# A change to a kernel

A Trainium2 kernel in raw Bass. Each change is traced through the code before it is run; then its result is given, and at the end why.

## The inputs

From the reference program:

~~~python
D_MODEL = 1024
BATCH = 1
SEQ = 512
DEPTH = 1
GRID_W = 64
NA_HEADS = 8
NA_HEAD_DIM = 64
NA_WIDTH = NA_HEADS * NA_HEAD_DIM
NA_KH_MAX = 8
NA_KW = 16
HY_WIDTH = 512
HY_ORDER = 2
HY_SHORT_K = 3
HY_EMB_DIM = 33
HY_FILTER_HIDDEN = 64
HY_FAST_DECAY_PCT = 0.3
HY_SLOW_DECAY_PCT = 1.5
HY_DECAY_TARGET = 1e-2
N_DIR = 2
N_BRANCH = 2
D_FF = 2816
QKV_COLS = 3 * NA_WIDTH
HY_COLS = (HY_ORDER + 1) * HY_WIDTH
GATE_COLS = N_BRANCH * D_MODEL
IN_COLS = QKV_COLS + HY_COLS + GATE_COLS
DN_ALPHA = (2 * DEPTH) ** 0.25
DN_BETA = (8 * DEPTH) ** -0.25
LN_EPS = 1e-5
kernel_name = 'hybrid_na2d_hyena_macaron_deepnorm'
~~~

The reference program's inputs, by name, type and shape:

~~~text
x: float32 [1, 512, 1024]
ln1_g: float32 [1, 1024]
ln1_b: float32 [1, 1024]
ffn1_w1: float32 [1, 1024, 2816]
ffn1_w3: float32 [1, 1024, 2816]
ffn1_w2: float32 [1, 2816, 1024]
w_in: float32 [1, 1024, 5120]
b_gate: float32 [1, 2048]
na_rpb: float32 [1, 8, 15, 31]
hy_short_w: float32 [1, 3, 1536]
hy_short_b: float32 [1, 1536]
hy_filt_w1: float32 [1, 33, 64]
hy_filt_b1: float32 [1, 64]
hy_filt_w2: float32 [1, 64, 64]
hy_filt_b2: float32 [1, 64]
hy_filt_w3: float32 [1, 64, 2048]
hy_filt_b3: float32 [1, 2048]
hy_filt_freq: float32 [1, 64]
hy_bias: float32 [1, 2, 512]
w_pa: float32 [1, 512, 1024]
w_pb: float32 [1, 512, 1024]
w_out: float32 [1, 1024, 1024]
ln2_g: float32 [1, 1024]
ln2_b: float32 [1, 1024]
ffn2_w1: float32 [1, 1024, 2816]
ffn2_w3: float32 [1, 1024, 2816]
ffn2_w2: float32 [1, 2816, 1024]
ln3_g: float32 [1, 1024]
ln3_b: float32 [1, 1024]
~~~

## The kernel

This version passes the check below. Parts that the changes do not touch are left out, as marked.

~~~python
from contextlib import ExitStack
import numpy as np
import concourse.bass as bass
from concourse import mybir
F32 = mybir.dt.float32
F32R = mybir.dt.float32r
ALU = mybir.AluOpType
ACT = mybir.ActivationFunctionType
AX = mybir.AxisListType
P = 128
D_MODEL, SEQ, D_FF = 1024, 512, 2816
GRID_W, KW, KH = 64, 16, 8
ROWS = SEQ // GRID_W
HEADS, HEAD_DIM = 8, 64
HY_WIDTH, HY_ORDER, EMB, HID = 512, 2, 33, 64
DEPTH = 1
ALPHA = (2 * DEPTH) ** 0.25
LN_EPS = 1e-5
DT = D_MODEL // P
FT = D_FF // P
CT = HY_WIDTH // P
TT = SEQ // P
HALF = SEQ // 2
UP_W = DT * P
DOWN_K = FT // 2
DOWN_W = DOWN_K * P
SLOTS = 4
UP_UNITS, DOWN_UNITS = 2 * FT, 2 * DT
FFN_UNITS = UP_UNITS + DOWN_UNITS
FFN_SLOTS = UP_UNITS + 2 * DOWN_UNITS
U_HYENA, U_Q, U_K, U_V, U_MIX, U_OUT = 0, 3 * CT, 4 * CT, 5 * CT, 6 * CT, 6 * CT + 3 * DT
MIX_UNITS = U_OUT + DT
RESIDUAL_TILES = DT
C_LN = 0
C_GATE = C_LN + 6 * DT
C_SW = C_GATE + 2 * DT
C_SB = C_SW + 9 * CT
C_HB = C_SB + 3 * CT
N_PARAM = C_HB + HY_ORDER * CT
SEG = (KH - 1) * (2 * KW - 1) + 2 * KW
BLOCKS = GRID_W // KW
KEYS = 2 * P
MASKED = -1e30
MAGIC = 1.5 * 2 ** 23
TWO_PI_PARTS = (6.28125, 0.0019350051879882812, 3.019916050561733e-07)
class Steps:
    def __init__(self, eng, sem):
        self.eng, self.sem, self.n, self.turn, self.first = eng, sem, 0, None, 0
    def then(self, ins):
        ins.then_inc(self.sem, 1)
        self.n += 1
        self.eng.wait_ge(self.sem, self.n if self.turn is None else self.turn + self.n)
    def loop(self, i, per_turn):
        self.turn, self.first, self.per_turn = i * per_turn, self.n, per_turn
    def end(self, turns):
        assert self.n - self.first == self.per_turn, (self.n - self.first, self.per_turn)
        self.n = self.first + turns * self.per_turn
        self.turn = None
def build(nc, xT, params, up1, down1, mix_units, up2, down2, ident, dft, feat, filt1, filt2, filt_cols,
          filt3, decay, rpb_seg, na_mask, out):
    with ExitStack() as ctx:
        base = (nc.sbuf_base + 63) // 64 * 64
        KB = 1024
        def at(name, shape, dt, offset):
            return nc.alloc_sbuf_tensor_at(name, shape, dt, offset=base + offset)
        def sem(name):
            return ctx.enter_context(nc.semaphore(name))
# ... lines 68 to 72 left out
        fixed = 64 * KB + 2 * DOWN_W * 4
        par = at("par", [P, N_PARAM], F32, fixed)
        mean_of = at("mean_of", [P, P], F32, fixed + 512)
        eye = at("eye", [P, P], F32, fixed + 1024)
        u_pad = at("u_pad", [P, SEQ + 2], F32, fixed + 1536)
        kernel_scale = at("kernel_scale", [P, HY_ORDER, CT], F32, fixed + 1536 + 2112)
        w_f1 = at("w_f1", [EMB, HID], F32, fixed + 3712)
        w_f2 = at("w_f2", [HID, HID], F32, fixed + 3712 + 256)
        f_cols = at("f_cols", [HID, 3], F32, fixed + 3712 + 512)
        one = at("one", [P, 1], F32, fixed + 3712 + 544)
        R = fixed + 3712 + 576
        y = at("y", [P, DT, SEQ], F32, R)
        act_gate = [y[:, p, :] for p in range(2)]
        h_prod = [y[:, 2 + p, :] for p in range(2)]
        h_hi = at("h_hi", [P, FT, SEQ], F32R, R + 16 * KB)
        h_lo = at("h_lo", [P, FT, SEQ], F32R, R + 60 * KB)
        squares = at("squares", [P, 2, SEQ], F32, R + 104 * KB)
        rstd = at("rstd", [P, SEQ], F32, R + 108 * KB)
        y_sum = at("y_sum", [P, SEQ], F32, R + 110 * KB)
        shift = at("shift", [P, SEQ], F32, R + 112 * KB)
        square_sum = at("square_sum", [P, SEQ], F32, R + 114 * KB)
        mean_left = shift
        offset_sq = at("offset_sq", [P, SEQ], F32, R + 116 * KB)
        feat_sb = at("feat_sb", [EMB, SEQ], F32, R + 118 * KB)
        hid1 = at("hid1", [HID, SEQ], F32, R + 120 * KB)
        arg = at("arg", [HID, SEQ], F32, R + 122 * KB)
        hid = at("hid", [HID + 1, SEQ], F32, R + 124 * KB)
        turns = at("turns", [HID, SEQ], F32, R + 126 * KB)
        z0 = at("z0", [P, CT, SEQ], F32, R)
        z1 = at("z1", [P, CT, SEQ], F32, R + 8 * KB)
        part2 = at("part2", [P, CT, SEQ], F32, R + 16 * KB)
        parts = [z0, z1, part2]
# ... lines 105 to 134 left out
        probsT = at("probsT", [P, 2, 2 * KEYS], F32, R + 108 * KB)
        neg_max = at("neg_max", [P, HEADS, BLOCKS], F32, R + 75 * KB)
        row_sum = at("row_sum", [P, HEADS, BLOCKS], F32, R + 75 * KB + 128)
        row_inv = at("row_inv", [P, HEADS, BLOCKS], F32, R + 75 * KB + 256)
        m_hi = at("m_hi", [P, DT, SEQ], F32R, R + 48 * KB)
        m_lo = at("m_lo", [P, DT, SEQ], F32R, R + 64 * KB)
        gate_a = at("gate_a", [P, 2, SEQ], F32, R + 96 * KB)
        gate_b = at("gate_b", [P, 2, SEQ], F32, R + 100 * KB)
        ps = [ctx.enter_context(nc.psum_tensor(f"ps{n}", [P, SEQ], F32)) for n in range(8)]
        MEAN, VAR = ps[6], ps[7]
        raw_loaded = [sem("raw_loaded0"), sem("raw_loaded1")]
        x_loaded = [sem(f"x_loaded{n}") for n in range(4)]
        small_loaded, filt_loaded = sem("small_loaded"), sem("filt_loaded")
        mixer_loaded, na_loaded, stored = sem("mixer_loaded"), sem("na_loaded"), sem("stored")
        unit_hi, unit_lo, ring_freed = sem("unit_hi"), sem("unit_lo"), sem("ring_freed")
        mean_set = sem("mean_set")
        x_hi_ready, x_ready = sem("x_hi_ready"), sem("x_ready")
        up_freed, gate_ready = sem("up_freed"), sem("gate_ready")
        h_hi_ready, h_ready = sem("h_hi_ready"), sem("h_ready")
        res_freed = sem("res_freed")
        y_summed, shift_mm, shifted, c_summed = sem("y_summed"), sem("shift_mm"), sem("shifted"), sem("c_summed")
        squared, square_added, mean_ready, var_ready = (
            sem("squared"), sem("square_added"), sem("mean_ready"), sem("var_ready"))
        centred = sem("centred")
        offset_ready, var_eps, std_ready = sem("offset_ready"), sem("var_eps"), sem("std_ready")
        scaled, final_ready = sem("scaled"), sem("final_ready")
        dve_step, pool_step, act_step = sem("dve_step"), sem("pool_step"), sem("act_step")
        hid_mm, arg_ready, hid_ready, ones_row = sem("hid_mm"), sem("arg_ready"), sem("hid_ready"), sem("ones_row")
        dft_hi_ready, dft_ready = sem("dft_hi_ready"), sem("dft_ready")
        proj_freed, pad_ready, conv_ready = sem("proj_freed"), sem("pad_ready"), sem("conv_ready")
        w_f3_ready, filt_mm, taps_made, taps_hi_ready, taps_ready = (
            sem("w_f3_ready"), sem("filt_mm"), sem("taps_made"), sem("taps_hi_ready"), sem("taps_ready"))
        energy_ready, energy_mm, energy_eps, energy_std, scale_ready = (
            sem("energy_ready"), sem("energy_mm"), sem("energy_eps"), sem("energy_std"), sem("scale_ready"))
# ... lines 169 to 175 left out
        bias_ready, score_mm, scored, max_ready, exp_ready, prob_ready = (
            sem("bias_ready"), sem("score_mm"), sem("scored"), sem("max_ready"), sem("exp_ready"),
            sem("prob_ready"))
        pt_mm, pt_ready, pv_mm, ya_hi_ready, ya_ready = (
            sem("pt_mm"), sem("pt_ready"), sem("pv_mm"), sem("ya_hi_ready"), sem("ya_ready"))
        gates_ready, m_made, m_hi_ready, m_ready = (
            sem("gates_ready"), sem("m_made"), sem("m_hi_ready"), sem("m_ready"))
        SHIFT_TILES = 4
        SHIFT_AFTER = (6, 5, 6)
        UNIT0 = {"ffn1": 0, "mix": FFN_UNITS, "ffn2": FFN_UNITS + MIX_UNITS}
        SLOT0 = {"ffn1": 0, "mix": FFN_SLOTS, "ffn2": FFN_SLOTS + MIX_UNITS}
        def pad_of(n):
            return u_pad1 if n >= 8 and n % 2 == 0 else u_pad
        AHEAD = 3
        V_BANK = (0, 6, 7, 1)
        def used(phase, slots):
            return SLOTS + SLOT0[phase] + slots
        FILL = (((8,), (9,), (10, 11), (12, 13), (14,)),
                ((15,), (16,), (17, 18), (19, 20), (21,)))
# ... lines 195 to 197 left out
        def _(sp):
# ... lines 199 to 202 left out
            sp.dma_start(par[:], params).then_inc(small_loaded, 16)
            sp.dma_start(eye[:], ident).then_inc(small_loaded, 16)
            sp.dma_start(feat_sb[:], feat).then_inc(filt_loaded, 16)
            sp.dma_start(w_f1[:], filt1).then_inc(filt_loaded, 16)
            sp.dma_start(w_f2[:], filt2).then_inc(filt_loaded, 16)
            sp.dma_start(f_cols[:], filt_cols).then_inc(filt_loaded, 16)
            def units(src, width, n, first):
                with sp.Fori(0, n // 2) as i:
                    for s in range(2):
                        sp.wait_ge(unit_lo, i * 2 + (first + s - 1))
                        sp.dma_start(raw[:, s, 0:width], src[i * 2 + s]).then_inc(raw_loaded[s], 16)
            def ffn(up, down, u0):
                skip = 2 if u0 == 0 else 0
                units(up[skip:], UP_W, UP_UNITS - skip, u0 + skip)
                units(down, DOWN_W, DOWN_UNITS, u0 + UP_UNITS)
# ... lines 218 to 235 left out
        def _(pool):
            pool.sem_inc(ring_freed, SLOTS)
            def split(slot, width, raw_slot, unit):
                hi = ring_hi[:, slot * UP_W:slot * UP_W + width]
                lo = ring_lo[:, slot * UP_W:slot * UP_W + width]
                pool.wait_ge(unit_hi, unit + 1)
                pool.tensor_tensor(lo, raw[:, raw_slot, 0:width], hi.bitcast(F32), ALU.subtract
                                   ).then_inc(unit_lo, 1)
            def square_adds(n):
                for d in range(1, DT - 1):
                    pool.wait_ge(squared, n * DT + d + 1)
                    other = squares[:, 0, :] if d == 1 else square_sum[:]
                    if d > 1:
                        pool.wait_ge(square_added, n * (DT - 2) + d - 1)
                    pool.tensor_tensor(square_sum[:], other, squares[:, d % 2, :], ALU.add
                                       ).then_inc(square_added, 1)
            def centre(n):
                pool.wait_ge(offset_ready, 2 * n + 1)
                pool.wait_ge(squared, (n + 1) * DT)
                for d in range(DT // 2, DT):
                    pool.tensor_tensor(y[:, d, :], y[:, d, :], mean_left[:], ALU.subtract).then_inc(centred, 1)
            def up_units(n, unit0, first=0):
                with pool.Fori(first, n // SLOTS) as i:
                    for s in range(SLOTS):
                        split(s, UP_W, s % 2, i * SLOTS + (unit0 + s))
            def down_units(unit0):
                with pool.Fori(0, DOWN_UNITS // 2) as i:
                    for s in range(2):
                        split(2 * s, DOWN_W, s, i * 2 + (unit0 + s))
            split(0, UP_W, 0, 0)
            pool.wait_ge(unit_lo, 2)
            split(2, UP_W, 0, 2)
            split(3, UP_W, 1, 3)
# ... lines 269 to 273 left out
            def mix_lo(n):
                while mix_lo_done[0] <= n:
                    m = mix_lo_done[0]
                    split(m % SLOTS, UP_W, m % 2, u0 + m)
                    mix_lo_done[0] += 1
            def energy_tile(n):
                t, sq = n % TT, tap_sq[n % 2]
                pool.wait_ge(taps_hi_ready, 2 * n + 2)
                if t == 0 and n:
                    pool.wait_ge(energy_mm, 1)
                for way in range(2):
                    if t == 0 and way == 0:
                        continue
                    first = sq[:, 0, :] if t == 0 else energy[:]
                    if not (n == 0 and way == 1):
                        pool.wait_ge(energy_ready, 2 * n + way - 1 - (n // TT))
                    pool.tensor_tensor(energy[:], first, sq[:, way, :], ALU.add).then_inc(energy_ready, 1)
            def sin_terms(o, kt):
                zs = spec_z[:, kt, 1]
                if kt == 0:
                    pool.wait_ge(spec_freed, 12 + 4 * o)
                if o or kt:
                    pool.wait_ge(spec_made, 2 * (2 * o + kt))
                pool.tensor_tensor(prod[1][:], zs, spec_k[o][:, kt, 1], ALU.mult).then_inc(sin_products, 1)
                pool.tensor_tensor(zs, zs, spec_k[o][:, kt, 0], ALU.mult).then_inc(sin_products, 1)
            mix_lo(1)
            centre(0)
            mix_lo(3)
            pool.wait_ge(mixer_loaded, 48)
            pool.wait_ge(dft_hi_ready, 1)
            pool.tensor_tensor(dft_lo[:], dft_raw[:], dft_hi[:].bitcast(F32), ALU.subtract).then_inc(dft_ready, 1)
            for n, units in enumerate((1, 1, 2, 3, TT + 1, TT + 1, TT + 2, TT + 2)):
                mix_lo(AHEAD + units)
                energy_tile(n)
            mix_lo(AHEAD + FILL[0][2][0])
            for o in range(HY_ORDER):
# ... lines 310 to 312 left out
                mix_lo(AHEAD + (FILL[1][2][0] if o == 0 else 6 * CT - 3))
            pool.wait_ge(na_loaded, 32)
            pool.wait_ge(gated, 2 * CT)
            for h in range(HEADS):
                if h == 2:
                    mix_lo(U_MIX + 3)
                if h >= 2:
                    pool.wait_ge(scored, 2 * (h - 1))
                pos = 0
                for c0, cols in ((8, 8), (8, 8), (16, 16), (0, 16), (16, 16), (0, 16), (16, 8), (16, 8)):
# ... lines 323 to 341 left out
        def _(pe):
            def mm3(out_ps, lhs_hi, lhs_lo, rhs_hi, rhs_lo, start, stop, **kw):
                pe.matmul(out_ps, lhs_hi, rhs_hi, start=start, stop=False, **kw)
                pe.matmul(out_ps, lhs_hi, rhs_lo, start=False, stop=False, **kw)
                return pe.matmul(out_ps, lhs_lo, rhs_hi, start=False, stop=stop, **kw)
            def tile_of(slot, k):
                a = slot * UP_W + k * P
                return ring_hi[:, a:a + P], ring_lo[:, a:a + P]
            def unit_times(slot, out_ps, mov_hi, mov_lo, tiles=DT, first=0, start=True, stop=True):
                for k in range(tiles):
                    w_hi, w_lo = tile_of(slot, k + first)
                    last = mm3(out_ps, w_hi, w_lo, mov_hi(k), mov_lo(k), start and k == 0,
                               stop and k == tiles - 1)
                return last
            x_tile = (lambda k: x_hi[:, k, :], lambda k: x_lo[:, k, :])
            def first_pair(unit0, x_count):
                for k0 in range(0, DT, 2):
                    for s in range(2):
                        if k0 == 0:
                            pe.wait_ge(unit_lo, unit0 + s + 1)
                        for k in (k0, k0 + 1):
                            if s == 0:
                                pe.wait_ge(x_ready, x_count + k + 1)
                            w_hi, w_lo = tile_of(s, k)
                            last = mm3(ps[s][:], w_hi, w_lo, x_hi[:, k, :], x_lo[:, k, :], k == 0, k == DT - 1)
                        if k == DT - 1:
                            last.then_inc(ring_freed, 1)
            def ffn_up(f, unit0, x_count):
                def turn(i, parts_of_turn):
                    for s in parts_of_turn:
                        if s % 2 == 0:
                            pe.wait_ge(up_freed, i * 2 + (f * FT + s // 2 + 1))
                        pe.wait_ge(unit_lo, i * SLOTS + (unit0 + s + 1))
                        unit_times(s, ps[s][:], *x_tile).then_inc(ring_freed, 1)
                pe.wait_ge(up_freed, f * FT + 1)
                first_pair(unit0, x_count)
                turn(0, (2, 3))
                with pe.Fori(1, FT // 2) as i:
                    turn(i, range(SLOTS))
            def ffn_down(f, r0, unit0):
# ... lines 382 to 397 left out
                shift_sum(2 * f)
                if f == 0:
                    pe.wait_ge(hid_ready, 1)
                    pe.matmul(ps[7][0:HID, :], w_f2[:], hid1[:], start=True, stop=True).then_inc(hid_mm, 1)
                out_tile(DT - 2)
                out_tile(DT - 1)
            def shift_sum(n):
                pe.wait_ge(y_summed, n + 1)
                pe.matmul(MEAN[:], mean_of[:], y_sum[:], start=True, stop=True).then_inc(shift_mm, 1)
            def layer_norm(n):
                pe.wait_ge(c_summed, n + 1)
                pe.matmul(MEAN[:], mean_of[:], y_sum[:], start=True, stop=False)
                pe.wait_ge(square_added, (n + 1) * (DT - 2))
                pe.matmul(VAR[:], mean_of[:], square_sum[:], start=True, stop=False)
                pe.wait_ge(res_freed, 2 + (n + 1) * DT)
                pe.matmul(MEAN[:], mean_of[:], y[:, DT - 1, :], start=False, stop=True).then_inc(mean_ready, 1)
                pe.wait_ge(squared, (n + 1) * DT)
                pe.matmul(VAR[:], mean_of[:], squares[:, 1, :], start=False, stop=True).then_inc(var_ready, 1)
            pe.wait_ge(mean_set, 3)
            ffn_up(0, 0, 0)
            pe.wait_ge(filt_loaded, 64)
            pe.matmul(ps[7][0:HID, :], w_f1[:], feat_sb[:], start=True, stop=True).then_inc(hid_mm, 1)
            ffn_down(0, 0, UP_UNITS)
            layer_norm(0)
            u0 = UNIT0["mix"]
            def project(n):
                pe.wait_ge(proj_freed, n + 1)
                pe.wait_ge(unit_lo, u0 + n + 1)
                unit_times(n % SLOTS, ps[n % 2][:], *x_tile).then_inc(ring_freed, 1)
            def filter_tile(n):
                o, t = n // TT, n % TT
                if n >= 2:
                    pe.wait_ge(taps_made, n - 1)
                if n == TT:
                    pe.wait_ge(spec_freed, 4)
                tokens = hid[:, t * P:(t + 1) * P]
                for way in range(2):
                    col = (way * HY_ORDER + o) * HY_WIDTH
                    last = pe.matmul(ps[2 + 2 * (n % 2) + way][:], tokens, w_f3[:, col:col + HY_WIDTH],
                                     start=True, stop=True)
                last.then_inc(filt_mm, 1)
            def spectrum(v0, src):
                for kt in range(2):
                    for rs in range(2):
                        v = v0 + 2 * kt + rs
                        if v - v0 >= 2:
                            pe.wait_ge(spec_freed, v - 1)
                        for odd in range(2):
                            for t in range(2):
                                hi, lo = (w[:, 2 * rs + odd, t, kt * P:(kt + 1) * P] for w in (dft_hi, dft_lo))
                                s_hi, s_lo = src(rs, 2 * odd + t)
                                last = mm3(ps[2 + 2 * rs + odd][:], hi, lo, s_hi, s_lo, t == 0, t == 1)
                        last.then_inc(spec_mm, 1)
            taps = lambda rs, t: (taps_hi[:, rs, t, :], taps_lo[:, rs, t, :])
            z_of = lambda rs, t: (zy_hi[:, t, :], zy_lo[:, t, :])
            def energy_sum(o):
                pe.wait_ge(energy_ready, (2 * TT - 1) * (o + 1))
                for c in range(CT):
                    last = pe.matmul(ps[7][:, o * CT + c:o * CT + c + 1], energy[:, c * P:(c + 1) * P], mean_of[:, 0:1],
                                     start=True, stop=True)
                last.then_inc(energy_mm, 1)
            def turn_z(o, tiles):
                for t in tiles:
                    if t >= 2:
                        pe.wait_ge(z_ready, o * TT + t - 1)
                    if o == 0 and t == 1:
                        pe.wait_ge(energy_eps, 1)
                    for c in range(CT):
                        last = pe.transpose(ps[6 + t % 2][:, c * P:(c + 1) * P],
                                            parts[o][:, c, t * P:(t + 1) * P], eye[:])
                    last.then_inc(zt_ready, 1)
# ... lines 469 to 510 left out
            def fill(o, part):
                for n in FILL[o][part]:
                    project(n)
# ... lines 514 to 544 left out
            def turn_probs(h):
                for j in range(2):
                    pe.wait_ge(prob_ready, 2 * h + j + 1)
                    if h >= 1:
                        pe.wait_ge(pt_ready, 2 * (h - 1) + j + 1)
                    for n in range(4):
                        last = pe.transpose(ps[4 + j][:, n * P:(n + 1) * P],
                                            probs[:, h % 3, 2 * j + n // 2, (n % 2) * P:(n % 2 + 1) * P], eye[:])
                    last.then_inc(pt_mm, 1)
# ... lines 554 to 621 left out
        def _(act):
            def split_x(pairs):
                for q in pairs:
                    act.wait_ge(x_loaded[q], 16)
                    for d in (2 * q, 2 * q + 1):
                        act.activation(x_hi[:, d, :], y[:, d, :], ACT.Copy).then_inc(x_hi_ready, 1)
            def unit_hi_of(width, slot, raw_slot, nth_load, slots_taken):
                act.wait_ge(raw_loaded[raw_slot], nth_load * 16)
                act.wait_ge(ring_freed, slots_taken)
                act.activation(ring_hi[:, slot * UP_W:slot * UP_W + width], raw[:, raw_slot, 0:width],
                               ACT.Copy).then_inc(unit_hi, 1)
            def up_hi(phase, n, i=0):
                unit_hi_of(UP_W, n % SLOTS, n % 2, i * 2 + (UNIT0[phase] // 2 + n // 2 + 1),
                           i * 4 + (SLOT0[phase] + n + 1))
            def down_hi(phase, n, i=0):
                unit_hi_of(DOWN_W, 2 * (n % 2), n % 2, i + ((UNIT0[phase] + UP_UNITS) // 2 + n // 2 + 1),
                           i * 4 + (SLOT0[phase] + UP_UNITS + 2 * (n + 1)))
            mix_hi_done = [0]
            def mix_hi(n):
                while mix_hi_done[0] <= min(n, MIX_UNITS - 1):
                    up_hi("mix", mix_hi_done[0])
                    mix_hi_done[0] += 1
            def ffn_up(f):
                phase = ("ffn1", "ffn2")[f]
                def tile(j, p, i):
                    act.wait_ge(ring_freed, i * 4 + used(phase, 2 * j + 2))
                    act.activation(act_gate[p], ps[2 * p][:], ACT.Silu).then_inc(gate_ready, 1)
                    act.wait_ge(up_freed, i * 2 + (2 + f * FT + j + 1))
                    act.activation(h_hi[:, i * 2 + j, :], h_prod[p], ACT.Copy).then_inc(h_hi_ready, 1)
                with act.Fori(0, FT // 2 - 1) as i:
                    for p in range(2):
                        up_hi(phase, 2 * p + AHEAD, i)
                        up_hi(phase, 2 * p + AHEAD + 1, i)
                        tile(p, p, i)
                up_hi(phase, UP_UNITS - 1)
                tile(FT - 2, 0, 0)
                down_hi(phase, 0)
                tile(FT - 1, 1, 0)
                down_hi(phase, 1)
                if f == 0:
                    act.wait_ge(arg_ready, 1)
                    act.activation(hid1[:], arg[:], ACT.Sin).then_inc(hid_ready, 1)
                with act.Fori(0, DOWN_UNITS // 2 - 1) as i:
                    for s in range(2):
                        down_hi(phase, 2 + s, i)
            def layer_norm(n, last):
                for d in range(DT):
                    if d < SHIFT_AFTER[n]:
                        act.wait_ge(shifted, sum(SHIFT_AFTER[:n]) + d + 1)
                    else:
                        act.wait_ge(res_freed, 2 + n * DT + d + 1)
                    if d >= 2:
                        act.wait_ge(square_added, n * (DT - 2) + max(d - 2, 1))
                    act.activation(squares[:, d % 2, :], y[:, d, :], ACT.Square).then_inc(squared, 1)
                    if n == 0 and d == SHIFT_AFTER[n] - 1:
                        act.wait_ge(arg_ready, 2)
                        act.activation(hid[0:HID, :], arg[:], ACT.Sin).then_inc(hid_ready, 1)
                    if d == DT - 2:
                        act.activation(one[:], mean_of[:, 0:1], ACT.Sqrt)
                        if n == 0:
                            mix_hi(1)
                        if n == 1:
                            up_hi("ffn2", 0)
                            up_hi("ffn2", 1)
                act.wait_ge(mean_ready, n + 1)
                act.activation(mean_left[:], MEAN[:], ACT.Copy).then_inc(offset_ready, 1)
                act.activation(offset_sq[:], MEAN[:], ACT.Square).then_inc(offset_ready, 1)
                act.wait_ge(var_eps, n + 1)
                act.activation(rstd[:], rstd[:], ACT.Sqrt).then_inc(std_ready, 1)
                if n == 0:
                    mix_hi(3)
                if n == 1:
                    up_hi("ffn2", 2)
                for d in range(DT):
                    b = par[:, (2 * n + 1) * DT + d:(2 * n + 1) * DT + d + 1]
                    act.wait_ge(scaled, n * DT + d + 1)
                    if last:
                        act.activation(y[:, d, :], y[:, d, :], ACT.Identity, bias=b).then_inc(final_ready, 1)
                    else:
                        act.activation(x_hi[:, d, :], y[:, d, :], ACT.Identity, bias=b).then_inc(x_hi_ready, 1)
# ... lines 702 to 709 left out
            act.wait_ge(mixer_loaded, 48)
            act.activation(dft_hi[:], dft_raw[:], ACT.Copy).then_inc(dft_hi_ready, 1)
            act.wait_ge(mean_set, 3)
            def pad_part(n):
# ... lines 714 to 719 left out
                act.wait_ge(ring_freed, used("mix", n + 1))
                act.activation(pad_of(n)[:, 1:SEQ + 1], ps[n % 2][:], ACT.Copy).then_inc(pad_ready, 1)
                act.activation(parts[part][:, c, :].rearrange("p (two s) -> p s two", two=2),
                               ps[n % 2][:].rearrange("p (s two) -> p s two", two=2), ACT.Identity,
# ... lines 724 to 726 left out
                act.sem_inc(proj_freed, 1)
            def by_group(dst, bank):
                act.activation(dst[:, 0:P].rearrange("p (s r w) -> p s r w", s=2, w=8),
                               bank.rearrange("p (r s w) -> p s r w", s=8, w=8)[:, 0:8:7], ACT.Copy)
                return act.activation(dst[:, P:].rearrange("p (g r w) -> p g r w", g=3, w=KW),
                                      bank.rearrange("p (r w) -> p r w", w=GRID_W)[:, :, 8:56].rearrange(
                                          "p r (g w) -> p g r w", w=KW), ACT.Copy)
            def tap_hi(n):
                act.wait_ge(taps_made, n + 1)
                if n == TT:
                    act.wait_ge(spec_mm, 4)
                if n >= 2:
                    act.wait_ge(energy_ready, 2 * (n - 1) - 1 - (n - 2) // TT)
                act.activation(taps_hi[:, :, n % TT, :], tap_pm[n % 2][:], ACT.Copy).then_inc(taps_hi_ready, 1)
                act.activation(tap_sq[n % 2][:], tap_pm[n % 2][:], ACT.Square).then_inc(taps_hi_ready, 1)
            def spec_evac(v0):
                for v in range(v0, v0 + 4):
                    act.wait_ge(spec_mm, v + 1)
                    if v >= 1:
                        act.wait_ge(spec_freed, v)
                    act.activation(half_spec[:], ps[2 + 2 * (v % 2)][:], ACT.Copy).then_inc(spec_half, 1)
            for n in (0, 1):
                pad_part(n)
# ... lines 750 to 764 left out
            def product_hi(o, kt):
                for rs in range(2):
                    act.wait_ge(spec_made, 4 * o + 2 * kt + rs + 1)
                    if kt:
                        act.wait_ge(inv_mm, 2 * o + rs + 1)
                    act.activation(zy_hi[:, 2 * rs:2 * rs + 2, :], spec_z[:, kt, rs], ACT.Copy
                                   ).then_inc(spec_hi_ready, 1)
            def take_qk(n):
                m = n - 3 * CT
                mix_hi(n + AHEAD)
                act.wait_ge(ring_freed, used("mix", n + 1))
                if m < CT:
                    act.activation(qT[:, m, :].rearrange("p (b r w) -> p b r w", r=ROWS, w=KW),
                                   ps[n % 2][:].rearrange("p (r b w) -> p b r w", r=ROWS, w=KW),
                                   ACT.Copy).then_inc(qk_ready, 1)
                else:
                    by_group(kT[:, m - CT, :], ps[n % 2][:]).then_inc(qk_ready, 1)
                act.wait_ge(qk_ready, m + 1)
                act.sem_inc(proj_freed, 1)
            def take_v(n):
                c = n - 5 * CT
                mix_hi(n + AHEAD)
                act.wait_ge(ring_freed, used("mix", n + 1))
                by_group(vT[:, c, :], ps[n % 2][:]).then_inc(vt_ready, 1)
                act.wait_ge(vt_ready, c + 1)
                act.sem_inc(proj_freed, 1)
            def take(n):
                (pad_part if n < 3 * CT else take_qk if n < 5 * CT else take_v)(n)
            def z_hi(o, tiles):
                for t in tiles:
                    act.wait_ge(zt_ready, o * TT + t + 1)
                    act.activation(zy_hi[:, t, :], ps[6 + t % 2][:], ACT.Copy).then_inc(z_hi_ready, 1)
# ... lines 797 to 814 left out
            def exp_scores(h):
                act.wait_ge(max_ready, h + 1)
                for b in range(BLOCKS):
                    last = act.activation(probs[:, h % 3, b, :], probs[:, h % 3, b, :], ACT.Exp,
                                          bias=neg_max[:, h, b:b + 1], accum_out=row_sum[:, h, b:b + 1])
                    last.then_inc(exp_ready, 1)
# ... lines 821 to 857 left out
        def _(dve):
            step = Steps(dve, dve_step)
            dve.memset(mean_of[:], 1.0 / D_MODEL).then_inc(mean_set, 1)
            dve.memset(hid[HID:HID + 1, :], 1.0).then_inc(ones_row, 1)
            dve.memset(u_pad[:, 0:1], 0.0).then_inc(mean_set, 1)
# ... lines 863 to 867 left out
            def ffn_up(f):
                with dve.Fori(0, FT // 2) as i:
                    for p in range(2):
                        dve.wait_ge(gate_ready, i * 2 + (f * FT + p + 1))
                        dve.tensor_tensor(h_prod[p], act_gate[p], ps[2 * p + 1][:], ALU.mult
                                          ).then_inc(up_freed, 1)
                        dve.wait_ge(h_hi_ready, i * 2 + (f * FT + p + 1))
                        dve.tensor_tensor(h_lo[:, i * 2 + p, :], h_prod[p], h_hi[:, i * 2 + p, :].bitcast(F32),
                                          ALU.subtract).then_inc(h_ready, 1)
            def residual(r0, scale, phase, slot0, slots):
                n = r0 // RESIDUAL_TILES
                S = SHIFT_AFTER[n]
                for d in range(DT):
                    if d < S:
                        dve.wait_ge(ring_freed, used(phase, slot0 + (d + 1) * slots))
                        dve.scalar_tensor_tensor(y[:, d, :], x_hi[:, d, :].bitcast(F32), scale,
                                                 ps[4 + d % 2][:], ALU.mult, ALU.add).then_inc(res_freed, 1)
                        dve.wait_ge(res_freed, 2 + r0 + d + 1)
                        step.then(dve.scalar_tensor_tensor(y[:, d, :], x_lo[:, d, :].bitcast(F32), scale,
# ... lines 887 to 895 left out
                    if d == S - 1:
# ... lines 897 to 901 left out
                        for e in range(S):
                            dve.tensor_tensor(y[:, e, :], y[:, e, :], shift[:], ALU.subtract).then_inc(shifted, 1)
                        dve.wait_ge(shifted, sum(SHIFT_AFTER[:n + 1]))
                        for e in range(S, DT):
# ... lines 906 to 913 left out
                    if d >= S:
                        dve.wait_ge(ring_freed, used(phase, slot0 + (d + 1) * slots))
                        dve.tensor_tensor(y[:, d, :], y[:, d, :], ps[4 + d % 2][:], ALU.add).then_inc(res_freed, 1)
                        if d < DT - 1:
                            dve.wait_ge(res_freed, 2 + r0 + d + 1)
                            last = dve.tensor_tensor(y_sum[:], y_sum[:], y[:, d, :], ALU.add)
                            if d == DT - 2:
                                last.then_inc(c_summed, 1)
                            else:
                                step.then(last)
            def layer_norm(n, eps, last):
                def centre(d):
                    step.then(dve.tensor_tensor(y[:, d, :], y[:, d, :], mean_left[:], ALU.subtract))
                dve.wait_ge(offset_ready, 2 * n + 1)
                dve.wait_ge(squared, (n + 1) * DT)
                centre(0)
                dve.wait_ge(offset_ready, 2 * n + 2)
                dve.wait_ge(var_ready, n + 1)
                dve.scalar_tensor_tensor(rstd[:], VAR[:], eps, offset_sq[:], ALU.add, ALU.subtract
                                         ).then_inc(var_eps, 1)
                for d in range(1, DT // 2):
                    centre(d)
                dve.wait_ge(std_ready, n + 1)
                step.then(dve.reciprocal(rstd[:], rstd[:]))
                def low(d):
                    dve.wait_ge(x_hi_ready, (n + 1) * DT + d + 1)
                    b = par[:, (2 * n + 1) * DT + d:(2 * n + 1) * DT + d + 1]
                    dve.scalar_tensor_tensor(x_lo[:, d, :], y[:, d, :], b, x_hi[:, d, :].bitcast(F32),
                                             ALU.add, ALU.subtract).then_inc(x_ready, 1)
                for d in range(DT):
                    if d >= DT // 2:
                        dve.wait_ge(centred, n * (DT // 2) + d - DT // 2 + 1)
                    g = par[:, 2 * n * DT + d:2 * n * DT + d + 1]
                    dve.scalar_tensor_tensor(y[:, d, :], y[:, d, :], g, rstd[:], ALU.mult, ALU.mult
                                             ).then_inc(scaled, 1)
                    if d >= 1 and not last:
                        low(d - 1)
                if not last:
                    low(DT - 1)
            def sin_argument(n):
                dve.wait_ge(filt_loaded, 64)
                dve.wait_ge(hid_mm, n + 1)
                step.then(dve.tensor_scalar(arg[:], ps[7][0:HID, :], f_cols[:, n:n + 1], f_cols[:, 2:3],
                                            ALU.add, ALU.mult))
                step.then(dve.tensor_scalar(turns[:], arg[:], float(1 / (2 * np.pi)), MAGIC, ALU.mult, ALU.add))
                step.then(dve.tensor_scalar(turns[:], turns[:], MAGIC, None, ALU.subtract))
                for part in TWO_PI_PARTS:
                    step.then(dve.scalar_tensor_tensor(arg[:], turns[:], -part, arg[:], ALU.mult, ALU.add))
                pi = 3.1415925
                dve.tensor_scalar(arg[:], arg[:], pi, -pi, ALU.min, ALU.max).then_inc(arg_ready, 1)
            for d in range(DT):
                if d == 2:
                    dve.wait_ge(unit_lo, 1)
                    dve.wait_ge(unit_hi, 2)
                    dve.tensor_tensor(ring_lo[:, UP_W:2 * UP_W], raw[:, 1, 0:UP_W],
                                      ring_hi[:, UP_W:2 * UP_W].bitcast(F32), ALU.subtract).then_inc(unit_lo, 1)
                dve.wait_ge(x_hi_ready, d + 1)
                dve.tensor_tensor(x_lo[:, d, :], y[:, d, :], x_hi[:, d, :].bitcast(F32), ALU.subtract
# ... lines 972 to 976 left out
            def short_conv(n):
                part, c = n // CT, n % CT
                dst = parts[part][:, c, :].rearrange("p (two s) -> p s two", two=2)
                dve.wait_ge(pad_ready, 2 * n + 2)
                for tap in (0, 2):
                    col = C_SW + tap * 3 * CT + n
                    src = pad_of(n)[:, tap:tap + SEQ].rearrange("p (s two) -> p s two", two=2)
                    last = dve.scalar_tensor_tensor(dst, src, par[:, col:col + 1], dst, ALU.mult, ALU.add)
                    if tap == 0:
                        step.then(last)
                last.then_inc(conv_ready, 1)
            def sum_filters():
                dve.wait_ge(mixer_loaded, 48)
                w = HY_ORDER * HY_WIDTH
                step.then(dve.tensor_tensor(w_f3[:, 0:w], w_f3[:, 0:w], w_f3[:, w:], ALU.add))
                dve.scalar_tensor_tensor(w_f3[:, w:], w_f3[:, w:], -2.0, w_f3[:, 0:w], ALU.mult, ALU.add
                                         ).then_inc(w_f3_ready, 1)
# ... lines 994 to 1008 left out
            def tap_low(n):
                dve.wait_ge(taps_hi_ready, 2 * n + 1)
                dve.tensor_tensor(taps_lo[:, :, n % TT, :], tap_pm[n % 2][:],
                                  taps_hi[:, :, n % TT, :].bitcast(F32), ALU.subtract).then_inc(taps_ready, 1)
            def kernel_energy():
                dve.wait_ge(energy_mm, 2)
                dve.tensor_scalar(kernel_scale[:].rearrange("p o c -> p (o c)"), ps[7][:, 0:HY_ORDER * CT],
                                  float(D_MODEL / 2 * SEQ ** 2), 1e-12 * SEQ ** 2, ALU.mult, ALU.add
                                  ).then_inc(energy_eps, 1)
            def spec_evac(v0, dst):
                for v in range(v0, v0 + 4):
                    kt, rs = (v - v0) // 2, v % 2
                    dve.wait_ge(spec_half, v + 1)
                    odd = ps[3 + 2 * rs][:]
                    dve.tensor_tensor(dst[:, kt, rs, 0, :], half_spec[:], odd, ALU.add)
                    if rs == 0:
                        last = dve.tensor_tensor(dst[:, kt, rs, 1, :], half_spec[:], odd, ALU.subtract)
                    else:
                        last = dve.tensor_tensor(dst[:, kt, rs, 1, :], odd, half_spec[:], ALU.subtract)
                    last.then_inc(spec_freed, 1)
            def product(o, kt):
                def low(rs):
                    dve.wait_ge(spec_hi_ready, 4 * o + 2 * kt + rs + 1)
                    part = slice(2 * rs, 2 * rs + 2)
                    dve.tensor_tensor(zy_lo[:, part, :], spec_z[:, kt, rs], zy_hi[:, part, :].bitcast(F32),
                                      ALU.subtract).then_inc(spec_ready, 1)
# ... lines 1035 to 1095 left out
            def z_low(o, tiles):
                for t in tiles:
                    dve.wait_ge(z_hi_ready, o * TT + t + 1)
                    dve.tensor_tensor(zy_lo[:, t, :], ps[6 + t % 2][:], zy_hi[:, t, :].bitcast(F32),
                                      ALU.subtract).then_inc(z_ready, 1)
# ... lines 1101 to 1131 left out
            def softmax_back(h):
                dve.wait_ge(exp_ready, BLOCKS * (h + 1))
                step.then(dve.reciprocal(row_inv[:, h, :], row_sum[:, h, :]))
                for b in range(BLOCKS):
                    last = dve.tensor_scalar(probs[:, h % 3, b, :], probs[:, h % 3, b, :],
                                             row_inv[:, h, b:b + 1], None, ALU.mult)
                    if b % 2:
                        last.then_inc(prob_ready, 1)
            def ya_low(c):
                dve.wait_ge(ya_hi_ready, c + 1)
                dve.tensor_tensor(by_block(ya_lo, c), ps[c % 2][:].rearrange(
                    "p (b r w) -> p b r w", b=BLOCKS, w=KW), by_block(ya_hi, c).bitcast(F32),
                    ALU.subtract).then_inc(ya_ready, 1)
# ... lines 1145 to 1174 left out
def _dft_tables():
    k = np.arange(HALF)[None, :]
    s = np.arange(HALF)[:, None]
    def angle(t):
        return np.pi * (((2 * k + 1) * t) % (4 * SEQ)) / (2 * SEQ)
    ce, se = np.cos(angle(2 * s)), np.sin(angle(2 * s))
    co, so = np.cos(angle(2 * s + 1)), np.sin(angle(2 * s + 1))
    tables = np.stack([ce, co, se, so, ce.T, se.T]).astype(np.float32)
    return np.ascontiguousarray(tables.reshape(6, 2, P, HALF).transpose(2, 0, 1, 3))
def _split_tokens():
    return np.concatenate([np.arange(0, SEQ, 2), np.arange(1, SEQ, 2)])
def _filter_features():
    t = np.linspace(0.0, 1.0, SEQ, dtype=np.float32)[:, None]
    bands = (EMB - 1) // 2
    w = (np.float32(2.0 * np.pi / SEQ) * np.arange(SEQ, dtype=np.float32))[:, None]
    f = np.linspace(1e-4, bands - 1, bands, dtype=np.float32)[None, :]
    z = np.concatenate([t, np.cos(f * w), -np.sin(f * w)], axis=-1).astype(np.float32)
    return np.ascontiguousarray(z[_split_tokens()].T)
def _decay():
    t = np.linspace(0.0, 1.0, SEQ, dtype=np.float32)[:, None]
    lo, hi = np.log(1e-2) / 1.5, np.log(1e-2) / 0.3
    deltas = np.abs(np.linspace(lo, hi, HY_WIDTH, dtype=np.float32))
    d = np.exp(-t * deltas).astype(np.float32)[_split_tokens()]
    return np.ascontiguousarray(d.reshape(TT, P, HY_WIDTH).transpose(1, 0, 2))
# ... lines 1199 to 1201 left out
    for b, first, second in ((0, (0, 56), (8, 16)), (1, (8, 16), (24, 32)), (3, (40, 48), (0, 56))):
# ... lines 1203 to 1213 left out
def _col_tiles(w, first, n):
    kt = w.shape[0] // P
    t = w[:, first:first + n * P].reshape(kt, P, n, P)
    return np.ascontiguousarray(t.transpose(2, 1, 0, 3)).reshape(n, P, kt * P)
def _up_units(w1, w3):
    return np.ascontiguousarray(np.stack([_col_tiles(w1, 0, FT), _col_tiles(w3, 0, FT)], axis=1)
                                ).reshape(UP_UNITS, P, UP_W)
def _down_units(w2):
    t = w2.reshape(2, DOWN_K, P, DT, P).transpose(3, 0, 2, 1, 4)
    return np.ascontiguousarray(t).reshape(DOWN_UNITS, P, DOWN_W)
def _mixer_units(w_in, w_pa, w_pb, w_out):
    a_w, h_w = 3 * HEADS * HEAD_DIM, 3 * HY_WIDTH
    ga, gb = _col_tiles(w_in, a_w + h_w, DT), _col_tiles(w_in, a_w + h_w + D_MODEL, DT)
    pab = np.concatenate([_col_tiles(w_pa, 0, DT), _col_tiles(w_pb, 0, DT)], axis=2)
    gates = np.stack([ga, gb, pab], axis=1).reshape(3 * DT, P, UP_W)
    return np.ascontiguousarray(np.concatenate([
        _col_tiles(w_in, a_w, 3 * CT), _col_tiles(w_in, 0, CT), _col_tiles(w_in, 512, CT),
        _col_tiles(w_in, 1024, CT), gates,
        _col_tiles(w_out, 0, DT)], axis=0))
def _bias_segments(rpb):
    flat = np.pad(rpb.reshape(HEADS, -1), ((0, 0), (8, 8)))
    out = np.empty((P, HEADS, SEG), np.float32)
    for rq in range(ROWS):
        for cq in range(KW):
            a = 8 + (KH - 1 - rq) * (2 * KW - 1) + (7 - cq)
            out[rq * KW + cq] = flat[:, a:a + SEG]
    return out
def _columns(v):
    return np.asarray(v).reshape(-1, P).T
def kernel(**inputs):
# ... lines 1244 to 1269 left out
    args = [nc.dram_tensor(n, v.shape, mybir.dt.from_np(v.dtype), kind="ExternalInput").ap()
            for n, v in arrays.items()]
    args.append(nc.dram_tensor("out_yT", (P, DT, SEQ), F32, kind="ExternalOutput").ap())
# ... lines 1273 to 1276 left out
~~~

## The check

Each version is built for the chip and then run in the instruction-level simulator with its race detector on. The run must end, and the outputs must be finite and agree with the reference within bounds. A version can fail by a data race, a semaphore race, a deadlock, NaN or inf, wrong values, a read of memory that it has not written, or a refusal by the build. The simulator fills memory that was never written with NaN and refuses most reads of bytes that still belong to an earlier tile.

## Change 1, to the kernel above

~~~diff
--- before.py
+++ after.py
@@ -80,19 +80,22 @@
         w_f2 = at("w_f2", [HID, HID], F32, fixed + 3712 + 256)
         f_cols = at("f_cols", [HID, 3], F32, fixed + 3712 + 512)
         one = at("one", [P, 1], F32, fixed + 3712 + 544)
-        R = fixed + 3712 + 576
+        mean_col = at("mean_col", [P, TT], F32, fixed + 3712 + 576)
+        deviation = at("deviation", [P, TT], F32, fixed + 3712 + 608)
+        mean_sq = at("mean_sq", [P, TT], F32, fixed + 3712 + 640)
+        R = fixed + 3712 + 704
         y = at("y", [P, DT, SEQ], F32, R)
         act_gate = [y[:, p, :] for p in range(2)]
         h_prod = [y[:, 2 + p, :] for p in range(2)]
         h_hi = at("h_hi", [P, FT, SEQ], F32R, R + 16 * KB)
         h_lo = at("h_lo", [P, FT, SEQ], F32R, R + 60 * KB)
         squares = at("squares", [P, 2, SEQ], F32, R + 104 * KB)
-        rstd = at("rstd", [P, SEQ], F32, R + 108 * KB)
+        rstd_diag = at("rstd_diag", [P, TT, P], F32, R + 108 * KB)
         y_sum = at("y_sum", [P, SEQ], F32, R + 110 * KB)
         shift = at("shift", [P, SEQ], F32, R + 112 * KB)
         square_sum = at("square_sum", [P, SEQ], F32, R + 114 * KB)
         mean_left = shift
-        offset_sq = at("offset_sq", [P, SEQ], F32, R + 116 * KB)
+        mean_diag = at("mean_diag", [P, TT, P], F32, R + 116 * KB)
         feat_sb = at("feat_sb", [EMB, SEQ], F32, R + 118 * KB)
         hid1 = at("hid1", [HID, SEQ], F32, R + 120 * KB)
         arg = at("arg", [HID, SEQ], F32, R + 122 * KB)
@@ -141,7 +144,8 @@
         gate_a = at("gate_a", [P, 2, SEQ], F32, R + 96 * KB)
         gate_b = at("gate_b", [P, 2, SEQ], F32, R + 100 * KB)
         ps = [ctx.enter_context(nc.psum_tensor(f"ps{n}", [P, SEQ], F32)) for n in range(8)]
-        MEAN, VAR = ps[6], ps[7]
+        MEAN, RSTD = ps[6], ps[7]
+        MEAN_COL, SQUARE_COL = ps[3], ps[2]
         raw_loaded = [sem("raw_loaded0"), sem("raw_loaded1")]
         x_loaded = [sem(f"x_loaded{n}") for n in range(4)]
         small_loaded, filt_loaded = sem("small_loaded"), sem("filt_loaded")
@@ -153,10 +157,12 @@
         h_hi_ready, h_ready = sem("h_hi_ready"), sem("h_ready")
         res_freed = sem("res_freed")
         y_summed, shift_mm, shifted, c_summed = sem("y_summed"), sem("shift_mm"), sem("shifted"), sem("c_summed")
-        squared, square_added, mean_ready, var_ready = (
-            sem("squared"), sem("square_added"), sem("mean_ready"), sem("var_ready"))
+        squared, square_added, mean_col_ready, square_col_ready = (
+            sem("squared"), sem("square_added"), sem("mean_col_ready"), sem("square_col_ready"))
         centred = sem("centred")
-        offset_ready, var_eps, std_ready = sem("offset_ready"), sem("var_eps"), sem("std_ready")
+        mean_diag_ready, mean_mm, mean_copied = sem("mean_diag_ready"), sem("mean_mm"), sem("mean_copied")
+        var_eps, std_ready = sem("var_eps"), sem("std_ready")
+        rstd_diag_ready, rstd_mm = sem("rstd_diag_ready"), sem("rstd_mm")
         scaled, final_ready = sem("scaled"), sem("final_ready")
         dve_step, pool_step, act_step = sem("dve_step"), sem("pool_step"), sem("act_step")
         hid_mm, arg_ready, hid_ready, ones_row = sem("hid_mm"), sem("arg_ready"), sem("hid_ready"), sem("ones_row")
@@ -182,6 +188,7 @@
             sem("gates_ready"), sem("m_made"), sem("m_hi_ready"), sem("m_ready"))
         SHIFT_TILES = 4
         SHIFT_AFTER = (6, 5, 6)
+        DVE_CENTRES = 2
         UNIT0 = {"ffn1": 0, "mix": FFN_UNITS, "ffn2": FFN_UNITS + MIX_UNITS}
         SLOT0 = {"ffn1": 0, "mix": FFN_SLOTS, "ffn2": FFN_SLOTS + MIX_UNITS}
         def pad_of(n):
@@ -250,9 +257,9 @@
                     pool.tensor_tensor(square_sum[:], other, squares[:, d % 2, :], ALU.add
                                        ).then_inc(square_added, 1)
             def centre(n):
-                pool.wait_ge(offset_ready, 2 * n + 1)
+                pool.wait_ge(mean_copied, n + 1)
                 pool.wait_ge(squared, (n + 1) * DT)
-                for d in range(DT // 2, DT):
+                for d in range(DVE_CENTRES, DT):
                     pool.tensor_tensor(y[:, d, :], y[:, d, :], mean_left[:], ALU.subtract).then_inc(centred, 1)
             def up_units(n, unit0, first=0):
                 with pool.Fori(first, n // SLOTS) as i:
@@ -404,15 +411,27 @@
             def shift_sum(n):
                 pe.wait_ge(y_summed, n + 1)
                 pe.matmul(MEAN[:], mean_of[:], y_sum[:], start=True, stop=True).then_inc(shift_mm, 1)
+            def sum_channels(bank, src, first, last):
+                for j in range(TT):
+                    mm = pe.matmul(bank[:, j:j + 1], src[:, j * P:(j + 1) * P], mean_of[:, 0:1],
+                                   start=first and j == 0, stop=last and j == TT - 1, skip_group_check=True)
+                return mm
+            def spread(n, bank, diag, diag_ready):
+                for j in range(TT):
+                    pe.wait_ge(diag_ready, n * TT + j + 1)
+                    mm = pe.matmul(bank[:, j * P:(j + 1) * P], mean_of[:], diag[:, j, :], start=True, stop=True)
+                return mm
             def layer_norm(n):
                 pe.wait_ge(c_summed, n + 1)
-                pe.matmul(MEAN[:], mean_of[:], y_sum[:], start=True, stop=False)
+                sum_channels(MEAN_COL, y_sum, True, False)
                 pe.wait_ge(square_added, (n + 1) * (DT - 2))
-                pe.matmul(VAR[:], mean_of[:], square_sum[:], start=True, stop=False)
+                sum_channels(SQUARE_COL, square_sum, True, False)
                 pe.wait_ge(res_freed, 2 + (n + 1) * DT)
-                pe.matmul(MEAN[:], mean_of[:], y[:, DT - 1, :], start=False, stop=True).then_inc(mean_ready, 1)
+                sum_channels(MEAN_COL, y[:, DT - 1, :], False, True).then_inc(mean_col_ready, 1)
                 pe.wait_ge(squared, (n + 1) * DT)
-                pe.matmul(VAR[:], mean_of[:], squares[:, 1, :], start=False, stop=True).then_inc(var_ready, 1)
+                sum_channels(SQUARE_COL, squares[:, 1, :], False, True).then_inc(square_col_ready, 1)
+                spread(n, MEAN, mean_diag, mean_diag_ready).then_inc(mean_mm, 1)
+                spread(n, RSTD, rstd_diag, rstd_diag_ready).then_inc(rstd_mm, 1)
             pe.wait_ge(mean_set, 3)
             ffn_up(0, 0, 0)
             pe.wait_ge(filt_loaded, 64)
@@ -683,11 +702,11 @@
                         if n == 1:
                             up_hi("ffn2", 0)
                             up_hi("ffn2", 1)
-                act.wait_ge(mean_ready, n + 1)
-                act.activation(mean_left[:], MEAN[:], ACT.Copy).then_inc(offset_ready, 1)
-                act.activation(offset_sq[:], MEAN[:], ACT.Square).then_inc(offset_ready, 1)
                 act.wait_ge(var_eps, n + 1)
-                act.activation(rstd[:], rstd[:], ACT.Sqrt).then_inc(std_ready, 1)
+                act.activation(deviation[:], deviation[:], ACT.Sqrt, scale=1.0 / D_MODEL ** 2
+                               ).then_inc(std_ready, 1)
+                act.wait_ge(mean_mm, n + 1)
+                act.activation(mean_left[:], MEAN[:], ACT.Copy).then_inc(mean_copied, 1)
                 if n == 0:
                     mix_hi(3)
                 if n == 1:
@@ -924,27 +943,36 @@
             def layer_norm(n, eps, last):
                 def centre(d):
                     step.then(dve.tensor_tensor(y[:, d, :], y[:, d, :], mean_left[:], ALU.subtract))
-                dve.wait_ge(offset_ready, 2 * n + 1)
-                dve.wait_ge(squared, (n + 1) * DT)
-                centre(0)
-                dve.wait_ge(offset_ready, 2 * n + 2)
-                dve.wait_ge(var_ready, n + 1)
-                dve.scalar_tensor_tensor(rstd[:], VAR[:], eps, offset_sq[:], ALU.add, ALU.subtract
+                def diagonal(dst, col, ready):
+                    for j in range(TT):
+                        dve.tensor_scalar(dst[:, j, :], eye[:], col[:, j:j + 1], None, ALU.mult
+                                          ).then_inc(ready, 1)
+                dve.wait_ge(mean_col_ready, n + 1)
+                step.then(dve.tensor_scalar(mean_col[:], MEAN_COL[:, 0:TT], float(D_MODEL), None, ALU.mult))
+                diagonal(mean_diag, mean_col, mean_diag_ready)
+                step.then(dve.scalar_tensor_tensor(mean_sq[:], mean_col[:], 1.0 / D_MODEL ** 2, mean_col[:],
+                                                   ALU.mult, ALU.mult))
+                dve.wait_ge(square_col_ready, n + 1)
+                dve.scalar_tensor_tensor(deviation[:], SQUARE_COL[:, 0:TT], eps, mean_sq[:], ALU.add, ALU.subtract
                                          ).then_inc(var_eps, 1)
-                for d in range(1, DT // 2):
-                    centre(d)
                 dve.wait_ge(std_ready, n + 1)
-                step.then(dve.reciprocal(rstd[:], rstd[:]))
+                step.then(dve.reciprocal(deviation[:], deviation[:]))
+                diagonal(rstd_diag, deviation, rstd_diag_ready)
+                dve.wait_ge(mean_copied, n + 1)
                 def low(d):
                     dve.wait_ge(x_hi_ready, (n + 1) * DT + d + 1)
                     b = par[:, (2 * n + 1) * DT + d:(2 * n + 1) * DT + d + 1]
                     dve.scalar_tensor_tensor(x_lo[:, d, :], y[:, d, :], b, x_hi[:, d, :].bitcast(F32),
                                              ALU.add, ALU.subtract).then_inc(x_ready, 1)
                 for d in range(DT):
-                    if d >= DT // 2:
-                        dve.wait_ge(centred, n * (DT // 2) + d - DT // 2 + 1)
+                    if d < DVE_CENTRES:
+                        centre(d)
+                    else:
+                        dve.wait_ge(centred, n * (DT - DVE_CENTRES) + d - DVE_CENTRES + 1)
+                    if d == 0:
+                        dve.wait_ge(rstd_mm, n + 1)
                     g = par[:, 2 * n * DT + d:2 * n * DT + d + 1]
-                    dve.scalar_tensor_tensor(y[:, d, :], y[:, d, :], g, rstd[:], ALU.mult, ALU.mult
+                    dve.scalar_tensor_tensor(y[:, d, :], y[:, d, :], g, RSTD[:], ALU.mult, ALU.mult
                                              ).then_inc(scaled, 1)
                     if d >= 1 and not last:
                         low(d - 1)
~~~

### Trace

1. The diff, hunk by hunk.
- Layout: adds `mean_col`, `deviation`, `mean_sq` ([128,4] F32, 16 bytes each) and moves `R` up 128 bytes. `rstd` becomes `rstd_diag` (2 KiB at R+108 KiB); `offset_sq` becomes `mean_diag` (2 KiB at R+116 KiB).
- PSUM: `MEAN, RSTD = ps[6], ps[7]`; `MEAN_COL, SQUARE_COL = ps[3], ps[2]`.
- Semaphores: `mean_ready`, `var_ready`, `offset_ready` go; `mean_col_ready`, `square_col_ready`, `mean_diag_ready`, `mean_mm`, `mean_copied`, `rstd_diag_ready`, `rstd_mm` arrive. `DVE_CENTRES = 2`.
- Pool: `centre` waits `mean_copied`, handles d=2..7.
- PE: `sum_channels`, `spread`, new `layer_norm`.
- ACT: square root of [128,4] first, then the copy of MEAN.
- DVE: diagonals, statistics in columns, centring of d=0,1 in the scaling loop, `RSTD[:]` read from PSUM.

2. Space. `fixed` is 65536+11264 = 76800. R is 76800+3712+704 = 81216 above base. `turns` ends at R+131072 = 212288. The Trainium skill puts usable SBUF at about 208 KiB, which is 212992 bytes after the scratch. That leaves a few hundred bytes for any alignment beyond the scratch; before it was 128 more. Growth is 128 bytes. The new columns occupy 576..592, 608..624 and 640..656, clear of `one` at 544 and of R at 704. R stays a multiple of 64.

3. The arithmetic. `mean_of` holds 1/1024. `sum_channels` uses `src[:, j*P:(j+1)*P]` as the stationary operand (channels × tokens) and `mean_of[:, 0:1]` as the moving one, so column j holds the mean over channels of tokens 128j..128j+127. MEAN_COL is the mean, `mean_col` is 1024·mean. `mean_sq` is mean_col²/1024² = mean². `deviation` is E[y²]+eps−mean². The root with `scale=1.0 / D_MODEL ** 2` gives std/1024; the reciprocal gives 1024/std. `spread` sums `mean_of` times a diagonal over k: each row receives 1024·v/1024 = v for its token. MEAN is the mean and RSTD is 1/std. All scales cancel.

4. Do the column groups lose sums? In bank 3, j=0 has start=True, which clears the bits of the whole bank over all four quadrants (M=128). j=1..3 have start=False on columns whose bits are clear, so they overwrite. The second call, `sum_channels(MEAN_COL, y[:, DT - 1, :], False, True)`, finds bits 0..3 set and adds. SQUARE_COL is interleaved but in bank 2, so its start cannot clear bank 3. In `spread` each j has start=True on disjoint columns; clearing bits leaves the data, and nothing accumulates there afterwards. The per-bank clearing rule gives the right numbers.

5. Are banks 2 and 3 free at the first write? In ffn1, tile 21 reads ps[2] on ACT (`gate_ready`) and ps[3] on DVE (`up_freed`). DVE waits `gate_ready` before its product. PE writes bank 3 after `pe.wait_ge(c_summed, n + 1)`, incremented by a much later DVE instruction. Both reads lie before that. Afterwards `filter_tile(0)` writes ps[2] and ps[3] without a wait of its own; PE has by then passed `rstd_diag_ready` 4, and DVE incremented that after reading both columns. For n=1 the bodies of gate and values are left out; `c_summed` 2 again stands between.

6. Does RSTD survive in ps[7] until the last scaling? DVE reads it for d=0..7. After layer_norm(0) the printed writes of ps[7] include `energy_sum` and `turn_z` and, by `V_BANK`, likely those for v. `energy_sum` waits `energy_ready`, which Pool reaches through `taps_hi_ready` and so `taps_made`, issued by DVE after this loop. After layer_norm(1), the feed-forward starts in banks 0 and 1 with `x_ready` waits; `low(7)` comes after the scaling of d=7. No PE write meets the reads. ACT reads ps[6], another bank, and its `mean_copied` comes before DVE's loop.

7. Semaphore counts. `mean_diag_ready` and `rstd_diag_ready` rise 4 per norm; waits are n·4+j+1: 1..4, 5..8, 9..12. `centred` rises 6 per norm; DVE waits n·6+d−1: 1 at n=0,d=2; 6 at d=7; 18 at n=2,d=7. `mean_mm`, `rstd_mm`, `mean_copied`, `var_eps` and `std_ready` rise once per norm and are waited at n+1. Each has one incrementing engine.

8. Is there a cycle? PE gives `mean_col_ready`, then waits `squared` 8 and gives `square_col_ready`, then waits for the mean diagonals. DVE builds these before waiting `square_col_ready`. DVE gives `var_eps`; ACT takes the root and gives `std_ready`; DVE builds the second diagonals. ACT waits `mean_mm`, for which PE needs only the first diagonals. `mean_copied` frees Pool and DVE. At n=0 Pool runs `mix_lo(1)` before `centre(0)`; ACT's `mix_hi(1)` lies before `mean_copied`, and `mix_hi(3)` after it needs only units 0 and 1 split, so nothing closes a loop.

9. The removed DVE wait `squared, (n + 1) * DT`: can `centre(0)` write y[0] while ACT still squares it? PE waits that same count before `square_col_ready`, which DVE waits. Ordered. Pool keeps its own wait. PE's reading of y[7] ends before `mean_col_ready`, which leads through diagonals, `mean_mm` and `mean_copied` to Pool's subtraction.

10. Same-engine hazards on DVE, where the Trainium skill warns that its drain does not make a read-after-write safe. `mean_col`, `mean_sq` and the reciprocal each go through `step.then`, which waits for the increment. `deviation` passes through ACT and `std_ready`. `centre` uses `step.then` before the scaling. The diagonals are read only by PE, behind their semaphores. `mean_diag` is rewritten at n+1 after `mean_copied` n+1 proved PE's reads done.

11. First reads. `eye` arrives by DMA on `small_loaded`, shared with `par`. The wait is in left-out lines; with two DMAs on one semaphore, 32 proves both landed, `eye` too, and that wait likely comes before DVE's first diagonal. `mean_of` was set by DVE and PE waits `mean_set` 3. `mean_left` is written by ACT before `mean_copied`.

12. Operands. Each DVE instruction has at most one PSUM tensor: MEAN_COL, SQUARE_COL with `mean_sq`, y with RSTD. Pool touches only SBUF. The one-column fp32 matmul has the form of `energy_sum`; `tensor_scalar` with a [P,1] scalar and None has the form in `softmax_back`. All are legal by the PSUM access rules.

13. Weighing. The riskiest new access is RSTD read from ps[7] through the scaling loop, closed by the `x_ready` and `taps_made` chains. Left-out DMA loads that could reuse R+108 or R+116 KiB, and the thin SBUF margin, remain small doubts. The forecast is that the run ends with matching values.

Verdict before the run: it passes the check (chance of passing: 87 in 100).

### Result

The version passed the check.

## Why change 1 passed

A near version failed with a data race:

~~~text
RaceCondition: Single-core race (core 0)
WRITE(mean_col_63) without proper synchronization with prior op READ(mean_col_63) which is DVE instruction #107, but this WRITE is only synchronized with DVE instructions through #106.
Prior Instruction I-4986 : DVE TensorScalarPtr wait:S[dve_step]>=28 out=[dt.float32@mean_diag_73_set:[[512, 128], [1, 128]]] in=[dt.float32@eye_56_set:[[128, 128], [1, 128]], dt.float32@mean_col_63_set:[[4, 128], [1, 1]]] op0=AluOpType.mult reverse0=False op1=AluOpType.bypass reverse1=False apply_transpose=False is_tensor_scalar_addr=False is_scalar_tensor_tensor=False is_tensor_tensor_scan=False negate_second_output=False  update:S[mean_diag_ready]++1
[cut]
~~~

From that version to this one:

~~~diff
--- before.py
+++ after.py
@@ -83,5 +83,6 @@
         mean_col = at("mean_col", [P, TT], F32, fixed + 3712 + 576)
         deviation = at("deviation", [P, TT], F32, fixed + 3712 + 608)
-        R = fixed + 3712 + 640
+        mean_sq = at("mean_sq", [P, TT], F32, fixed + 3712 + 640)
+        R = fixed + 3712 + 704
         y = at("y", [P, DT, SEQ], F32, R)
         act_gate = [y[:, p, :] for p in range(2)]
@@ -950,8 +951,8 @@
                 step.then(dve.tensor_scalar(mean_col[:], MEAN_COL[:, 0:TT], float(D_MODEL), None, ALU.mult))
                 diagonal(mean_diag, mean_col, mean_diag_ready)
-                step.then(dve.scalar_tensor_tensor(mean_col[:], mean_col[:], 1.0 / D_MODEL ** 2, mean_col[:],
+                step.then(dve.scalar_tensor_tensor(mean_sq[:], mean_col[:], 1.0 / D_MODEL ** 2, mean_col[:],
                                                    ALU.mult, ALU.mult))
                 dve.wait_ge(square_col_ready, n + 1)
-                dve.scalar_tensor_tensor(deviation[:], SQUARE_COL[:, 0:TT], eps, mean_col[:], ALU.add, ALU.subtract
+                dve.scalar_tensor_tensor(deviation[:], SQUARE_COL[:, 0:TT], eps, mean_sq[:], ALU.add, ALU.subtract
                                          ).then_inc(var_eps, 1)
                 dve.wait_ge(std_ready, n + 1)
~~~

The place where the near version broke is the vector engine's reuse of the small column buffers. `diagonal(mean_diag, mean_col, mean_diag_ready)` issues four `tensor_scalar` instructions that read `mean_col`. None of them increments `dve_step`, and the vector engine waits on nothing from them before the square of the mean. Here the square goes to `mean_sq[:]`, so no write overtakes those reads.

The near version wrote the square back into `mean_col[:]`. Its message names that pair's read: I-4986, DVE instruction #107, a multiply of `eye` by `mean_col` after `dve_step` 28. The write was ordered only through #106, likely the `step.then` that filled `mean_col`. I-4986 is likely the first diagonal, since it carries that wait.

The rule, from the message: a write of a whole buffer needs a proven order after earlier reads of its columns, even on one engine. The code here meets it. In the next norm, `mean_col` is rewritten after `mean_copied`, which follows the matrix engine's waits on all four diagonals. `mean_sq` is rewritten after `std_ready`, which follows `var_eps`, the increment of its reader. `deviation` is rewritten after `rstd_mm`.

On a chip. No chip run of this version is shown, and a pass in the simulator leaves that open.

The trace in hindsight. The forecast was right. Step 10 came nearest to the deciding hazard, but among the vector engine's own accesses it tested read-after-write only (its write-after-read check was of `mean_diag` against the matrix engine's reads); it did not ask whether the square of the mean could overwrite the `mean_col` that the diagonals read, and step 13 ranked `RSTD` as the riskiest access instead. Steps 7 and 8 supply counts and chains that close that reuse across norms. Step 5 for n=1 and step 11's `small_loaded` wait rest on left-out lines, as does step 6 where it says `taps_made` comes from the vector engine. The pass settles, for the checker, the doubts about the left-out DMA loads and the thin space margin.

To carry over. When a change adds a small buffer read by several vector instructions that signal another engine's semaphore, check that no later vector write reuses it before a wait that covers those reads, in the same pass and in the next one.
